# A change to a kernel

A Trainium2 kernel in Tile. Each change is traced through the code before it is run; then its result is given, and at the end why.

## The inputs

From the reference program:

~~~python
D_MODEL = 1024
BATCH = 1
SEQ = 512
DEPTH = 1
D_FF = 2816
A_WIDTH = 512
A_GROUPS = 8
A_GROUP_DIM = A_WIDTH // A_GROUPS
CHUNK = 128
B_HEADS = 8
B_QK_DIM = 64
B_V_DIM = 2 * B_QK_DIM
B_WIDTH = B_HEADS * B_V_DIM
ROPE_THETA = 500000.0
ROT_DIM = B_QK_DIM // 4
Q_BLOCK = 128
NORM_EPS = 1e-6
LN_EPS = 1e-5
COL_SIZES = (D_MODEL, D_MODEL, 2 * A_WIDTH,
             B_HEADS * 2 * B_QK_DIM, B_HEADS * 2 * B_QK_DIM, B_WIDTH)
IN_COLS = sum(COL_SIZES)
COL_SPLITS = tuple(int(c) for c in np.cumsum(COL_SIZES)[:-1])
_first_inputs = first_inputs
_narrow_inputs = first_inputs
D_SSM = 512
SSM_GROUP = 16
N_SSM_GROUPS = D_SSM // SSM_GROUP
SSM_STATE = 64
D_ATTN = D_MODEL - D_SSM
HEAD_DIM = 64
N_Q_HEADS = D_ATTN // HEAD_DIM
N_KV_HEADS = 2
Q_PER_KV = N_Q_HEADS // N_KV_HEADS
KV_DIM = N_KV_HEADS * HEAD_DIM
D_IN = D_SSM + D_ATTN + 2 * KV_DIM
WINDOW = 128
BLOCK = 128
N_BUCKETS = 32
MAX_DISTANCE = 128
CONV_WIDTH = 3
N_MOD = 6
EPS = 1e-6
NEG_INF = -1e30
def setup_inputs(seed=0):
    out = dict(first_inputs(seed))
    for name, value in second_inputs(seed + 1).items():
        if name != "x":
            out[name + "_2"] = value
    return out
def setup_inputs(seed=0):
    import zlib
    import numpy as np
    out = dict(_drawn_inputs(seed))
    spreads = {}
    factors = {'a_ln_gain': 4.415,
     'a_ln_bias': 4.485,
     'b_lambda_q1': 53.12,
     'norm1_w_2': 4.799,
     'lam_re_2': 64.0,
     'lam_im_2': 38.496,
     'log_dt_2': 45.56,
     'ssm_b_re_2': 48.976,
     'ssm_b_im_2': 52.64,
     'ssm_c_re_2': 53.52,
     'ssm_c_im_2': 51.296,
     'b_glu_2': 8.0,
     'q_norm_w_2': 8.0,
     'k_norm_w_2': 8.0,
     'sinks_2': 189.535,
     'out_norm_ssm_2': 6.604,
     'out_norm_attn_2': 6.439,
     'norm2_w_2': 4.353,
     'conv_b_2': 8.0}
    for name, (base, spread) in spreads.items():
        noise = np.random.default_rng([zlib.crc32(name.encode()), seed]).standard_normal(out[name].shape)
        drawn = base * np.exp(spread * noise) if base else spread * noise
        out[name] = jnp.asarray(drawn.astype(out[name].dtype))
    for name, factor in factors.items():
        out[name] = (out[name] * factor).astype(out[name].dtype)
    return out
~~~

## The kernel

This version passes the check below. Parts that the changes do not touch are left out, as marked.

~~~python
import math
from collections import deque
from contextlib import ExitStack
import numpy as np
import concourse.bass as bass
import concourse.tile as tile
from concourse import mybir
from concourse._compat import with_exitstack
from concourse.masks import make_identity
F32 = mybir.dt.float32
F32R = mybir.dt.float32r
I32 = mybir.dt.int32
# ... lines 13 to 17 left out
P = 128
S = 512
D = 1024
DFF = 2816
NFF = DFF // P
# ... lines 23 to 43 left out
def hybrid_blocks_kernel(ctx: ExitStack, tc: tile.TileContext, A: dict, out: bass.AP):
    nc = tc.nc
    A = {k: (v[0] if v.shape[0] == 1 and len(v.shape) > 1 else v) for k, v in A.items()}
# ... lines 47 to 50 left out
    rp = ctx.enter_context(tc.tile_pool(name="raw", bufs=3))
    wp = ctx.enter_context(tc.tile_pool(name="split", bufs=3))
# ... lines 53 to 55 left out
    V, SC, G, T = nc.vector, nc.scalar, nc.gpsimd, nc.tensor
    count = [0]
    def nm(s):
        count[0] += 1
        return f"{s}_{count[0]}"
    def slot(d=F32):
        n = nm("a")
        return apool.tile([P, 512], d, tag="a", name=n)
# ... lines 64 to 69 left out
    def const(shape, name, d=F32):
        return cp.tile(shape, d, tag=name, name=name)
    def dram(shape, name):
# ... lines 73 to 78 stand in the diff
            s.left, s.tiles = [], {}
# ... lines 80 to 92 stand in the diff
        def pump(s, most=3):
            while s.nraw < len(s.raws):
                src, (a, b), own = s.raws[s.nraw]
                if own is not None:
                    if s.first[s.nraw] > s.nsplit + own:
# ... lines 98 to 100 left out
                    s.tiles[s.nraw] = t
# ... lines 102 to 105 left out
                n = nm("raw")
                t = rp.tile([P, 2048], F32, tag="raw", name=n)
                v = t[:, : a * b].rearrange("p (a b) -> p a b", b=b)
                if isinstance(src, list):
                    n = a // len(src)
                    for i, part in enumerate(src):
                        nc.sync.dma_start(v[:, i] if n == 1 else v[:, n * i : n * i + n], part)
                else:
                    nc.sync.dma_start(v, src)
# ... lines 115 to 121 stand in the diff
            if any(r not in s.tiles for r in rids):
                s.finish()
            assert all(r in s.tiles for r in rids), (rid, s.nraw, s.live)
            raw = tuple(s.tiles[r] for r in rids) if several else s.tiles[rid]
            if fn is not None:
                fn(raw)
                s.ready[s.nsplit] = None
            else:
                v = view(raw)
                a, b = (4, 256) if isinstance(v, list) else (len(v), 512) if several else v.shape[1:]
                n = nm("w")
                hi = wp.tile([P, 1024], F32R, tag="hi", name=n + "h")
                lo = wp.tile([P, 1024], F32R, tag="lo", name=n + "l")
                hi = hi[:, : a * b].rearrange("p (a b) -> p a b", b=b)
                lo = lo[:, : a * b].rearrange("p (a b) -> p a b", b=b)
                if isinstance(v, list):
                    parts = [(q, *(t[:, :, P * g : P * g + P].rearrange("p k (j h) -> p k j h", j=8) for t in (hi, lo)))
                             for g, q in enumerate(v)]
                elif several:
                    parts = [(q, hi[:, i], lo[:, i]) for i, q in enumerate(v)]
# ... lines 142 to 146 left out
                def rest():
# ... lines 148 to 157 left out
        def used(s, rid):
            for r in rid if isinstance(rid, tuple) else (rid,):
                s.left[r] -= 1
                if s.left[r] == 0:
                    s.live -= s.raws[r][2] is None
                    del s.tiles[r]
            s.pump()
        def finish(s):
            while s.rest:
                s.rest.popleft()()
        def ahead(s, n=2):
            s.finish()
            while s.nsplit < len(s.units):
                have = sum(1 for i in range(s.ntaken, s.nsplit) if s.units[i][2] is None)
                if have >= n:
                    break
                s.split()
        def take(s, keep=2):
            while s.units[s.ntaken][2] is not None:
                if s.ntaken >= s.nsplit:
                    s.split()
                s.ntaken += 1
            if s.ntaken >= s.nsplit:
                s.split()
            s.finish()
# ... lines 183 to 190 stand in the diff
        return w[r0 : r0 + nk * P, c0 : c0 + nc_].rearrange("(k p) c -> p k c", p=P)
    def add_cols(w, c0, ncols, also=None, fillers=None):
        for c in range(c0, c0 + ncols, 256):
            r = ws.raw(kview(w, 0, 8, c, 256), (8, 256))
            for j in range(2):
                ws.unit(r, lambda t, j=j: t[:, :, j * P : (j + 1) * P],
                        also=also and not j and (lambda t, i=(c - c0) // 256: also(t, i)))
            if fillers:
                add_mod(fillers.popleft())
    def add_slab(w, c0, ncols=512, r0=0, nk=8, kpu=2, also=None):
        kpr = 2048 // ncols
        for k in range(0, nk, kpr):
            n = min(kpr, nk - k)
            r = ws.raw(kview(w, r0 + k * P, n, c0, ncols), (n, ncols))
            for j in range(0, n, kpu):
                ws.unit(r, lambda t, j=j: t[:, j : j + kpu, :], also=also and (lambda t, k=k, j=j: also(t[:, j : j + kpu], k + j)))
# ... lines 207 to 221 left out
    def add_pairs(wa, a0, wb, b0, fillers=(), start=False, also=None):
        fillers = deque(fillers)
        for p in range(NFF // 2):
            if start and p == 0:
                for j in range(2):
                    for w, c in ((wa, a0), (wb, b0)):
                        ws.unit(ws.raw(kview(w, 0, 8, c + j * P, P), (8, P)), lambda t: t)
                continue
            ra = ws.raw(kview(wa, 0, 8, a0 + p * 256, 256), (8, 256))
            rb = ws.raw(kview(wb, 0, 8, b0 + p * 256, 256), (8, 256))
            for j in range(2):
                for i, r in enumerate((ra, rb)):
                    ws.unit(r, lambda t, j=j: t[:, :, j * P : (j + 1) * P],
                            also=(lambda t, i=i: also(t, i)) if also and p == 0 and j == 1 else None)
            for _ in range(2):
                if fillers:
                    add_mod(fillers.popleft())
        return fillers
    def add_mod(it):
        cg, k = it
        r = ws.raw(A["w_mod_2"][k * P : (k + 1) * P, cg * 2048 : (cg + 1) * 2048].rearrange("p (a b) -> p a b", b=512), (4, 512))
        ws.unit(r, fn=lambda t, cg=cg, k=k: mod_step(t, cg, k))
    def add_down(w, fillers=()):
        fillers = deque(fillers)
        for r_ in range(2):
            for k in range(0, NFF, 4):
                n = min(4, NFF - k)
                r = ws.raw(kview(w, k * P, n, r_ * 512, 512), (n, 512))
                for j in range(0, n, 2):
                    ws.unit(r, lambda t, j=j: t[:, j : j + 2, :])
                if fillers:
# ... lines 253 to 258 stand in the diff
        def blk(r, c, j0, n):
            return v[r][:, j0 : j0 + n, c * 512 : c * 512 + 512]
        chunks = [(0, 4), (4, 4), (8, 3)]
        units = [(0, j, min(2, JP - j)) for j in range(0, JP, 2)]
        main = []
        for q in ORDER:
            add = {"q1": (0, 1), "q5": (1, 1), "q6": (1, 0)}.get(q)
# ... lines 266 to 281 stand in the diff
                        side_ids[j] = ids
                also = None
                if q == "q3":
                    also = lambda ts, js=js: [nc.gpsimd.dma_start(t, blk(0, 1, i, 1)[:, 0], accum_op=ALU.add) for t, i in zip(ts, js)]
                ws.unit(side_ids[j] if q == "q7" else ids, lambda ts: ts, also=also)
    side_ids = {}
    def pair_order(i):
        return ("q1", "q5", "q6", "q3", "q7", "q2", "q4") if i else ("q1", "q2", "q5", "q6", "q7", "q3", "q4")
    HALF = (NFF - 2) // 2
    GROUPS = HALF // 2
    class Sums:
        def __init__(s, name, w, c0):
            n = HALF * P
            s.blk = {(r, c): w[512 * r : 512 * r + 512, c0 + 2 * P + c * n : c0 + 2 * P + c * n + n] for r in range(2) for c in range(2)}
            s.t = {k: dram([512, n], f"{name}_t{k}") for k in range(1, 5)}
        def of(s, q):
            return {"q1": s.blk[0, 0], "q2": s.blk[1, 0], "q3": s.blk[1, 1], "q4": s.t[4], "q5": s.t[1], "q6": s.t[2], "q7": s.t[3]}[q]
        def phases(s):
            b, t = s.blk, s.t
            for adds, pairs in ((False, ((1, b[0, 0]), (3, b[1, 1]))), (True, ((1, b[0, 1]), (3, b[0, 1]))), (False, ((2, t[1]),)),
                                (True, ((2, b[1, 1]),)), (False, ((4, t[2]),)), (True, ((4, b[1, 0]),))):
                ops = []
                for to, src in pairs:
                    for r in range(0, 512, P):
                        if adds:
                            ops.append(lambda o=t[to][r : r + P], i=src[r : r + P]: nc.gpsimd.dma_start(o, i, accum_op=ALU.add))
                        else:
                            ops.append(lambda o=t[to][r : r + P], i=src[r : r + P]: nc.sync.dma_start(o, i))
                yield ops
    def sums_beside(*sums):
# ... lines 312 to 330 stand in the diff
    w_in = A["w_in"]
    add_cols(w_in, 2048, 512)
    for c0 in (2560, 3072, 3584, 4096, 4608, 5120, 5632):
        add_slab(w_in, c0)
        add_mod(mods.popleft())
    add_mod(mods.popleft())
# ... lines 337 to 339 left out
    add_cols(A["b_w_proj"], 0, 1024, fillers=mods)
    add_cols(A["w_out"], 0, 1024, fillers=mods)
    add_fast_pairs(gate2, A["ffn2_w_gate"], 0, up2, A["ffn2_w_up"], 0, mods)
    assert not mods
    add_down(A["ffn2_w_down"])
    add_slab(A["w_in_2"], 1024, 256, kpu=4, also=lambda v, k: shift_rows("kv", v, k, 0))
    for i in range(2):
        add_slab(A["w_in_2"], 512 + 256 * i, 256, kpu=4, also=lambda v, k, i=i: shift_rows(("q", i), v, k, 0))
    add_cols(A["w_in_2"], 0, 512, also=lambda v, i: shift_rows(("u", i), v, 0, 0))
    last = add_half(A["w_out_2"], 512, most=3)
# ... lines 350 to 356 stand in the diff
        ws.finish()
        for _ in range(n):
            while sides:
# ... lines 360 to 362 left out
                except StopIteration:
                    sides.popleft()
    def drain():
        while sides:
            tick()
# ... lines 368 to 384 left out
    def load_cols(specs, name, eng=nc.gpsimd):
        rows = slot()
        at, n = {}, 0
        for key, src, r, halves in specs:
# ... lines 389 to 417 left out
    first = load_cols([("ffn1_norm", rows_of("ffn1_norm"), 8, False)], "colsN", nc.sync)
# ... lines 419 to 426 left out
        for _ in range(n):
# ... lines 428 to 433 left out
    st = {}
    def mm(p, a, b, first, last):
        T.matmul(p, a, b, start=first, stop=last)
# ... lines 437 to 444 left out
    waiting = deque()
    def later(fn):
        waiting.append(fn)
        while len(waiting) > 1:
            waiting.popleft()()
    def flush():
        while waiting:
            waiting.popleft()()
    def sumsq(m, src, scale=1.0, before=None, eng=None):
# ... lines 454 to 457 left out
        SC.activation(q, src, AF.Square, scale=scale)
        def rest():
# ... lines 460 to 464 left out
    def new_x(m, gain, src, to, scale=1.0, eng=None):
        h, l = slot(F32R), slot(F32R)
        SC.activation(h, src, AF.Copy, scale=gain)
        to[0][m], to[1][m] = h, l
# ... lines 469 to 476 left out
        SC.activation(h, src, AF.Copy, scale=scale)
        V.scalar_tensor_tensor(l, src, scale, f32(h), ALU.mult, ALU.subtract)
        return h, l
    def steps(*fns):
        def gen():
            for f in fns:
                f()
                yield
        sides.append(gen())
    def nop():
# ... lines 487 to 510 left out
    def rsqrt_small(dst, src, scale, which=0):
        SC.activation(dst, src, AF.Sqrt, bias=eps_t[:, which : which + 1], scale=scale)
        V.reciprocal(dst, dst)
    def interleaved(pa, pb, wa, wb, hook, after=False):
# ... lines 515 to 526 left out
    def woven_pair(hook):
        wa, wb = ws.take(1), ws.take(1)
# ... lines 529 to 531 left out
    def pair_layer(n, done, ticks, last, begin=0, mid=None):
        for i in range(begin, n):
            if i == n - 1:
                last()
            if i == 0:
                wa = ws.take(0 if mid else 1)
                wb = ws.take(0 if mid else 1)
                pa, pb = ps(), ps()
                interleaved(pa, pb, wa, wb, mid)
                ws.ahead(2)
                tick(ticks)
            else:
                prs = []
                for _ in range(2):
                    w = ws.take()
                    p = ps()
                    for k in range(8):
                        mmw(p, w[0][:, k], w[1][:, k], xh[k], xl[k], k == 0, k == 7)
                        if k == 3:
                            ws.finish()
                            if ticks > 1:
                                tick()
                    prs.append(p)
                    tick(max(1, ticks - 1))
                pa, pb = prs
            done(i, pa, pb)
    def cols_layer(n, done, src_h, src_l, ticks=1, mid=None):
        for i in range(0, n, 2):
            pair = []
            if i == 0:
                wa = ws.take(1)
                wb = ws.take(1)
# ... lines 564 to 585 left out
    def slab_layer(done, ticks=1):
# ... lines 587 to 601 left out
    def half_layer(n, src_h, src_l, done, ticks=1, mid=None):
# ... lines 603 to 619 left out
    class Down:
        def __init__(s, hid):
            s.hid, s.parts = hid, {}
        def start(s):
            s.ahead(0, 0, 2)
        def ahead(s, rnd, k, n):
            for _ in range(n):
                if k >= NFF:
                    rnd, k = rnd + 1, 0
                if rnd < 2 and (rnd, k) not in s.parts:
                    s.parts[rnd, k] = split_act(s.hid[k])
                k += 1
    def down_layer(down, token_major, done, ticks=1):
        parts = down.parts
        for rnd in range(2):
            pt = [ps() for _ in range(4)]
            for u in range(NFF // 2):
                w = ws.take()
                down.ahead(rnd, 2 * u + 2, 4 if u == NFF // 2 - 1 else 2)
                order = [(kk, t) for kk in range(2) for t in range(4)]
                if u == NFF // 2 - 1:
                    order = [(kk, t) for t in range(4) for kk in range(2)]
                for kk, t in order:
                    k = 2 * u + kk
                    h, l = parts[rnd, k]
                    if token_major:
                        mmx(pt[t], h[:, t * P : (t + 1) * P], l[:, t * P : (t + 1) * P], w[0][:, kk], w[1][:, kk],
                            k == 0, k == NFF - 1)
                    else:
                        mmw(pt[t], w[0][:, kk, t * P : (t + 1) * P], w[1][:, kk, t * P : (t + 1) * P], h, l,
                            k == 0, k == NFF - 1)
                    if u == NFF // 2 - 1 and kk == 1:
                        done(rnd, t, pt[t])
                    if (kk, t) == order[3]:
                        ws.finish()
                del parts[rnd, 2 * u], parts[rnd, 2 * u + 1]
                tick(ticks)
    class FastPairs:
# ... lines 658 to 664 stand in the diff
                        10: [lambda: s.cut("q4")]}
        def source(s, q, k):
            t, at = {"q1": (s.x[k], 0), "q2": (s.x[k + 4], 0), "q4": (s.x[k + 4], 1), "q6": (s.x[k], 0), "q7": (s.x[k], 1),
                     "q5": (s.g[k], 1), "q3": (s.g[k], 0)}[q]
            return t[:, 256 * at : 256 * at + 256]
        def cut(s, q):
            for k in range(4):
                src = s.source(q, k)
                p = s.parts[q, k] = slot(F32R)
                SC.activation(p[:, :256], src, AF.Copy)
                s.half.append((p, src))
        def cut_rest(s):
            while s.half:
                p, src = s.half.popleft()
                V.tensor_tensor(p[:, 256:], src, f32(p[:, :256]), ALU.subtract)
# ... lines 680 to 685 left out
        def s2(s, k):
            e = s.x[k][:, :256]
            V.tensor_tensor(e, s.g[k][:, 256:], e, ALU.subtract)
# ... lines 689 to 691 left out
        def run(s, ticks, last):
            at = 0
            for i in range(GROUPS):
                bank, kept = {}, {}
                for q in pair_order(i):
                    for j in range(2):
# ... lines 698 to 700 left out
                        while s.late and s.late[0][0] <= at:
                            s.late.popleft()[1]()
                        small_work = s.beside.pop(at, [])
                        if q == "q2":
                            b = bank["x", j] = ps()
                        elif q in ("q1", "q5"):
                            b = bank["y" if q == "q1" else "z", j] = ps()
                        else:
                            b = bank["z" if q == "q3" else "y", j]
                        fresh = q in ("q1", "q2", "q5")
                        for f in small_work:
                            f()
                        for k in range(4):
                            for a in range(2):
                                p = s.parts[q, k]
                                h, l = p[:, :256], p[:, 256:]
                                wh, wl = w[0][:, 4 * a + k], w[1][:, 4 * a + k]
                                for n, (v, u) in enumerate(((wh, h), (wh, l), (wl, h))):
                                    T.matmul(b[:, 256 * a : 256 * a + 256], v, u, start=fresh and k == 0 and a == 0 and n == 0,
                                             stop=k == 3 and n == 2, skip_group_check=True)
                            if k == 1:
# ... lines 722 to 727 stand in the diff
            while s.late:
                s.late.popleft()[1]()
        def evict(s, at, i, q, j, b, kept):
            m = 2 + 2 * i + j
            def keep(key):
                def f():
                    o = kept[key, j] = slot()
                    SC.copy(o, b)
# ... lines 736 to 748 stand in the diff
                "q7": [out("q5", m + HALF, 1, ALU.subtract, True)], "q4": [last]}[q])
    def ffn(next_gain, ticks, mid=None, fast=None):
        hid = [None] * NFF if fast else []
# ... lines 752 to 757 left out
        def gate_up(i, pg, pu):
# ... lines 759 to 765 left out
            while held:
                gate_up_1(*held.pop(0))
        def gate_up_1(pg, pu):
# ... lines 769 to 771 left out
            SC.activation(g, g, AF.Silu)
            V.tensor_tensor(u, pu, r, ALU.mult)
            V.tensor_tensor(u, u, g, ALU.mult)
            hid.append(u)
        def first(k):
# ... lines 777 to 782 left out
        def normed(k):
            xn[k] = slot()
            V.scalar_tensor_tensor(xn[k], x[k], C[fast][:, k : k + 1], st["r"], ALU.mult, ALU.mult)
            if k == 3:
                layer.cut("q1")
            if k == 1:
# ... lines 789 to 795 stand in the diff
            SC.activation(o, t[:, :256], AF.Silu)
            def rest():
                V.tensor_tensor(o, t[:, 256:], o, ALU.mult)
            return rest
        down = Down(hid)
        if fast:
            xn = [None] * 8
            layer = FastPairs(xn, halves)
            pairs = [woven_pair(first), woven_pair(normed)]
            tick()
            def scaled(t):
                V.tensor_tensor(t[0], t[0], r, ALU.mult)
                SC.activation(t[0], t[0], AF.Silu)
                V.tensor_tensor(t[1], t[1], r, ALU.mult)
            r = st["r"]
            steps(*[nop] * 16)
            for i in range(2):
                t = [slot(), slot()]
                for o, p in zip(t, pairs[i]):
# ... lines 815 to 825 stand in the diff
        def done(rnd, t, p):
            m = 4 * rnd + t
            if m == 4:
                warm_sqrt()
            n = slot()
            V.scalar_tensor_tensor(n, p, 0.5, x[m], ALU.mult, ALU.add)
            x[m] = n
            new_x(m, C[next_gain][:, m : m + 1], n, (xh, xl))
            if m == 7:
                flush()
        down_layer(down, False, done)
# ... lines 837 to 842 left out
    def sin_cos(sin, cos, a):
        SC.activation(sin, a, AF.Sin)
        SC.activation(cos, a, AF.Abs)
        SC.activation(cos, cos, AF.Sin, scale=-1.0, bias=halfpi)
    E = {}
# ... lines 848 to 871 left out
        for key, g in (("q", gq), ("k", gk)):
# ... lines 873 to 918 left out
        for half in range(2):
# ... lines 920 to 922 left out
        for half in range(2):
# ... lines 924 to 943 left out
    def prep_cols():
# ... lines 945 to 955 left out
        cb = A["conv_b_2"].rearrange("(k p) -> k p", p=P)
# ... lines 957 to 960 left out
        for _ in range(16):
# ... lines 962 to 973 left out
    def prep_bias():
        rb = slot()
# ... lines 976 to 984 left out
        for b, lo, hi in t5_runs():
# ... lines 986 to 1078 left out
        for half in range(2):
# ... lines 1080 to 1187 left out
    modT = const([P, 48], "modT")
# ... lines 1189 to 1238 left out
    def shift_rows(key, v, k0, c, pool=True):
        if not pool:
            a = part[key] = slot()
            for k in range(8):
                if k:
                    V.scalar_tensor_tensor(a[:, 0:256], v[:, k], modT[:, c + k : c + k + 1], a[:, 0:256], ALU.mult, ALU.add)
                else:
                    V.tensor_scalar(a[:, 0:256], v[:, k], modT[:, c : c + 1], None, ALU.mult)
            return
        for k in range(k0, k0 + v.shape[1], 2):
            b = slot()
            G.tensor_tensor(b.rearrange("p (k c) -> p k c", c=256), v[:, k - k0 : k - k0 + 2],
                            modT[:, c + k : c + k + 2].unsqueeze(2).broadcast_to([P, 2, 256]), ALU.mult)
            if k == 0:
                part[key] = b
            else:
                G.tensor_tensor(part[key], part[key], b, ALU.add)
        if k == 6:
            G.tensor_tensor(part[key][:, 0:256], part[key][:, 0:256], part[key][:, 256:512], ALU.add)
# ... lines 1258 to 1269 left out
        SC.activation(xh[m], p, AF.Copy, scale=gain)
# ... lines 1271 to 1301 left out
    drain()
# ... lines 1303 to 1324 left out
        SC.activation(v, p, AF.Gelu, scale=rc[:, t : t + 1])
# ... lines 1326 to 1356 left out
    def qk_slab(which, half):
# ... lines 1358 to 1360 left out
        def done(t, p):
            z, q = slot(), slot()
            SC.activation(z, p, AF.Copy, scale=rc[:, t : t + 1])
            SC.activation(q, z, AF.Square)
            later(lambda: V.tensor_reduce(ssq[:, t], q.rearrange("p (h d) -> p h d", d=64), AX.X, ALU.add))
            zs.append(z)
# ... lines 1367 to 1376 left out
        def trans():
            dst = qT if which == "q" else kT
            col = E["gv"][:, 0:1] if which == "q" else E["gv"][:, 1:2]
# ... lines 1380 to 1409 left out
    for half in range(2):
        for h in range(4):
            vh[4 * half + h] = slot()
        def done(t, p, half=half):
            for h in range(4):
                o = vh[4 * half + h][:, t * P : (t + 1) * P]
                i = p[:, h * P : (h + 1) * P]
                if h % 2:
                    SC.activation(o, i, AF.Copy, scale=rc[:, t : t + 1])
                else:
                    V.tensor_scalar(o, i, rc[:, t : t + 1], None, ALU.mult)
        slab_layer(done, 2)
    drain()
# ... lines 1423 to 1499 left out
        for _, h in fin:
            finish(h)
            outs.append((0, h))
        for _ in range(4):
# ... lines 1504 to 1511 left out
    def gate(lst):
        def done(i, p):
            g = slot()
            V.tensor_tensor(g, p, r, ALU.mult)
            SC.activation(g, g, AF.Tanh, scale=0.5)
            lst.append(g)
        return done
# ... lines 1519 to 1522 left out
    cols_layer(8, gate(gb), xh, xl, 2)
    mh, ml = [None] * 8, [None] * 8
    def done_b(i, p):
# ... lines 1526 to 1528 left out
        SC.activation(h, gb[i], AF.Copy)
# ... lines 1530 to 1533 left out
    cols_layer(8, done_b, ybh, ybl, mid=lambda k: tick() if k < 7 else drain())
# ... lines 1535 to 1540 left out
        new_x(i, C["ffn2_norm"][:, i : i + 1], n, (xh, xl))
        if i == 7:
            flush()
# ... lines 1544 to 1549 stand in the diff
        h = slot()
        V.tensor_tensor(h, x[m], r, ALU.mult)
        a, b, l = slot(F32R), slot(), slot(F32R)
        SC.activation(a, h, AF.Identity, scale=scale[:, m : m + 1], bias=shift[:, m : m + 1])
        if m % 2:
            V.tensor_scalar(b, h, scale[:, m : m + 1], shift[:, m : m + 1], ALU.mult, ALU.add)
        else:
            SC.activation(b, h, AF.Identity, scale=scale[:, m : m + 1], bias=shift[:, m : m + 1])
        later(lambda: V.tensor_tensor(l, b, f32(a), ALU.subtract))
        st["h"][0].append(a)
        st["h"][1].append(l)
    def use_modulated():
        flush()
        xh[:], xl[:] = st["h"]
    u_d = dram([32, 16, 8, 64], "u_d")
    s5 = {}
    def load_s5(key, src, n):
        three = len(src.shape) == 3
        s5[key] = []
# ... lines 1569 to 1575 left out
    def slab256(done, by_k=False, mid=None):
# ... lines 1577 to 1645 left out
    qss, qz, q2 = {}, {}, [None] * 4
    def q_half(half):
        qss[half] = const([P, 4, 4], f"qss{half}")
        qz[half] = [slot(), slot()]
        def done(t, p):
            z = qz[half][t // 2][:, (t % 2) * 256 : (t % 2) * 256 + 256]
            V.scalar_tensor_tensor(z, p[:, 0:256], st["rc"][:, t : t + 1], qs[:, 256 * half : 256 * half + 256], ALU.mult, ALU.add)
            q = slot()
            SC.activation(q[:, 0:256], z, AF.Square)
            later(lambda: V.tensor_reduce(qss[half][:, t], heads_view(q, 4), AX.X, ALU.add))
# ... lines 1656 to 1692 left out
    def sc2(n, i):
        h0 = 4 * (i // 2) + i % 2
        rows = slice(64 * (i % 2), 64 * (i % 2) + 64)
        lo = 0 if n else P
# ... lines 1697 to 1713 left out
    def tr2(n, i):
# ... lines 1715 to 1718 left out
        lo = 0 if n else 1
# ... lines 1720 to 1727 left out
    def pv2(n, i):
# ... lines 1729 to 1732 left out
        lo = 0 if n else 1
# ... lines 1734 to 1773 left out
        for r_, key in ((0, "er"), (1, "ei")):
# ... lines 1775 to 1849 left out
    drain()
# ... lines 1851 to 1853 left out
    drain()
# ... lines 1855 to 1890 left out
    drain()
# ... lines 1892 to 1900 left out
    drain()
# ... lines 1902 to 1905 left out
        SC.activation(t, p, AF.Tanh, scale=0.5, bias=E["hb"][:, i : i + 1])
# ... lines 1907 to 1913 left out
    def done_o3(i, p):
# ... lines 1915 to 1919 left out
        while held:
            i, p = held.pop(0)
            t = slot()
            V.scalar_tensor_tensor(t, p, modT[:, 16 + i : 17 + i], st["rs"], ALU.mult, ALU.mult)
            V.tensor_tensor(t, t, x[i], ALU.add)
            x[i] = t
            new_x(i, E["scale2"][:, i : i + 1], t, (xh, xl), eng=G if i < 6 else V)
# ... lines 1927 to 1935 left out
    def x_tokens(cg, t):
        p = ps()
        for m in range(4):
            T.transpose(p[:, m * P : (m + 1) * P], x[4 * cg + m][:, t * P : (t + 1) * P], ident)
        xt[cg, t] = slot()
# ... lines 1941 to 1962 stand in the diff
        if k == 5:
            ws.finish()
        if k == 6:
            st["r"] = norm_rows(st["rc"])
# ... lines 1967 to 1995 stand in the diff
            V.tensor_tensor(g, e, o, ALU.subtract)
            V.tensor_tensor(e[:, 256:], e[:, :256], e[:, 256:], ALU.subtract)
            V.tensor_tensor(g[:, :256], g[:, 256:], g[:, :256], ALU.subtract)
        def begin(s, n):
            for _ in range(n):
                if not s.todo:
                    return
                q, j = s.todo.popleft()
                t, at = {"q1": (hid[2 * j], 0), "q5": (s.g[j], 1), "q6": (hid[2 * j], 0), "q3": (s.g[j], 0),
                         "q7": (hid[2 * j], 1), "q2": (hid[2 * j + 1], 0), "q4": (hid[2 * j + 1], 1)}[q]
                src = t[:, 256 * at : 256 * at + 256]
                p = slot(F32R)
                SC.activation(p[:, :256], src, AF.Copy)
                s.parts[q, j] = p
                s.half.append((p, src))
        def end(s):
            while s.half:
                p, src = s.half.popleft()
                V.tensor_tensor(p[:, 256:], src, f32(p[:, :256]), ALU.subtract)
        def ahead(s, n):
            s.begin(n)
            s.end()
        def run(s):
            bank = {k: [ps() for _ in range(2)] for k in ("y", "x", "z")}
            kept = {}
            late = deque()
# ... lines 2022 to 2036 left out
            def c12(t):
                o = kept["v"][t]
                V.tensor_tensor(o, bank["z"][t], o, ALU.subtract)
                put(0, t, 1, o)
            def c22(t):
                o = kept["q5"][t]
                V.tensor_tensor(o, o, bank["y"][t], ALU.subtract)
                put(1, t, 1, o)
            def c21(t):
                o = slot()
                V.tensor_tensor(o, bank["y"][t], E["g2"][0], ALU.mult)
                V.tensor_tensor(xt[0, 2 + t], xt[0, 2 + t], o, ALU.add)
            def s2(j):
                e = hid[2 * j][:, :256]
                V.tensor_tensor(e, s.g[j][:, 256:], e, ALU.subtract)
            for q in ORDER:
                b = {"q2": "x", "q4": "x", "q5": "z", "q3": "z"}.get(q, "y")
                if q == "q4":
                    bank["x"] = [ps() for _ in range(2)]
                banks = bank[b]
# ... lines 2057 to 2063 stand in the diff
                            late.popleft()()
                    order = [(i, t) for i in js for t in range(2)]
                    if j + 2 >= JP or (q == "q4" and j + 4 >= JP):
# ... lines 2067 to 2085 stand in the diff
                             "q2": [lambda: c11(0), lambda: c11(1)],
                             "q5": [lambda: keep("q5", "z")],
                             "q6": [lambda: keep("v", "y")],
                             "q3": [lambda: c12(0), lambda: c12(1)],
                             "q7": [lambda: c22(0), lambda: c22(1), lambda: c21(0), lambda: c21(1)],
                             "q4": []}[q])
            for t in range(2):
                o = slot()
                V.tensor_tensor(o, bank["x"][t], E["g2"][0], ALU.mult)
# ... lines 2095 to 2102 stand in the diff
        'b_lambda_q2', 'b_lambda_k2', 'b_subln', 'b_w_proj', 'w_out', 'ffn2_norm', 'ffn2_w_gate', 'ffn2_w_up',
        'ffn2_w_down', 'c_2', 'w_mod_2', 'b_mod_2', 'norm1_w_2', 'w_in_2', 'lam_re_2', 'lam_im_2', 'log_dt_2',
        'ssm_b_re_2', 'ssm_b_im_2', 'ssm_c_re_2', 'ssm_c_im_2', 'ssm_d_2', 'w_glu_2', 'b_glu_2', 'q_norm_w_2',
        'k_norm_w_2', 'rel_bias_2', 'sinks_2', 'out_norm_ssm_2', 'out_norm_attn_2', 'w_out_2', 'norm2_w_2',
        'w_up_2', 'conv_w_2', 'conv_b_2', 'w_down_2']
_OUTS = [((1, 512, 1024), 'float32')]
def kernel(**inputs):
# ... lines 2110 to 2121 left out
    for i, (shape, dtype) in enumerate(_OUTS):
# ... lines 2123 to 2129 left out
~~~

## The check

Each version is built for the chip and then run in the instruction-level simulator with its race detector on. The run must end, and the outputs must be finite and agree with the reference within bounds. A version can fail by a data race, a semaphore race, a deadlock, NaN or inf, wrong values, a read of memory that it has not written, or a refusal by the build. The simulator fills memory that was never written with NaN and refuses most reads of bytes that still belong to an earlier tile. Tile gives a tile its slot at its first write; tiles of one tag take their slots in the order in which the code first writes them, while other ready work may be reordered; a deadlock over slots is found when the kernel is built. The race detector takes semaphore waits and drains, with what follows from them, as order. Queue order serves between TensorE's matmuls and transposes, except in the row-tile case below; on another engine it does not order a compute instruction's write after an earlier compute instruction's read, whatever the distance. It also counts as data races, when nothing orders them, two engines on one PSUM bank and 32-partition quadrant, reads included; two matmuls from different row tiles of one tiling mode into one bank and quadrant; and two Pool instructions in which different Q7 cores both read or both write the same 16 partitions, the cores being counted from each operand's start partition. A wait on an engine's compute instruction covers its earlier compute instructions. Most reads of SBUF or PSUM bytes last written under another tensor's name are refused, padding included.

## Change 1, to the kernel above

~~~diff
--- before.py
+++ after.py
@@ -73,6 +73,11 @@
         return dp.tile(shape, F32, tag=name, name=name)
     def f32(t):
         return t.bitcast(F32)
+    class Tiles:
+        def __init__(s, tiles):
+            s.t = tiles
+        def __getitem__(s, at):
+            return s.t[at[1] // 4][:, at[1] % 4 * P : at[1] % 4 * P + P]
     class Stream:
         def __init__(s):
             s.raws, s.units, s.first = [], [], []
@@ -80,13 +85,16 @@
             s.nraw = s.nsplit = s.ntaken = s.live = 0
             s.ready = {}
             s.rest = deque()
-            s.beside, s.pace = deque(), 1
+            s.beside, s.pace, s.many = deque(), 1, 1
+            s.slow, s.begun = set(), {}
         def raw(s, src, shape, own=None):
             s.raws.append((src, shape, own))
             s.left.append(0)
             s.first.append(len(s.units))
             return len(s.raws) - 1
-        def unit(s, rid, view=None, fn=None, also=None):
+        def unit(s, rid, view=None, fn=None, also=None, slow=False):
+            if slow:
+                s.slow.add(len(s.units))
             s.units.append((rid, view, fn, also))
             for r in rid if isinstance(rid, tuple) else (rid,):
                 s.left[r] += 1
@@ -115,7 +123,24 @@
                 s.tiles[s.nraw] = v
                 s.live += 1
                 s.nraw += 1
+        def begin_slow(s, n):
+            rid, view, _, _ = s.units[n]
+            v = view(s.tiles[rid])
+            hi, lo = [slot(F32R) for _ in range(2)], [slot(F32R) for _ in range(2)]
+            for a in range(2):
+                h, l = (t[a].rearrange("p (k c) -> p k c", c=P) for t in (hi, lo))
+                SC.activation(h, v[:, 4 * a : 4 * a + 4], AF.Copy)
+                SC.activation(l, f32(h), AF.Copy, scale=-1.0)
+                nc.gpsimd.dma_start(l, v[:, 4 * a : 4 * a + 4], accum_op=ALU.add)
+            s.begun[n] = (Tiles(hi), Tiles(lo))
+            s.used(rid)
         def split(s):
+            if s.nsplit in s.slow:
+                if s.nsplit not in s.begun:
+                    s.begin_slow(s.nsplit)
+                s.ready[s.nsplit] = s.begun.pop(s.nsplit)
+                s.nsplit += 1
+                return
             rid, view, fn, also = s.units[s.nsplit]
             several = isinstance(rid, tuple)
             rids = rid if several else (rid,)
@@ -183,8 +208,11 @@
             w = s.ready.pop(s.ntaken)
             s.ntaken += 1
             s.ahead(keep)
-            if s.beside and s.ntaken % s.pace == 0:
-                s.beside.popleft()()
+            if s.nsplit in s.slow and s.nsplit not in s.begun and s.units[s.nsplit][0] in s.tiles:
+                s.begin_slow(s.nsplit)
+            if s.pace and s.ntaken % s.pace == 0:
+                for _ in range(min(s.many, len(s.beside))):
+                    s.beside.popleft()()
             return w
     ws = Stream()
     def kview(w, r0, nk, c0, nc_):
@@ -253,6 +281,7 @@
                     add_mod(fillers.popleft())
         assert not fillers
     JP = NFF // 2
+    JO = (0, 6, 1, 7, 2, 8, 3, 9, 4, 10, 5)
     ORDER = ("q1", "q2", "q5", "q6", "q3", "q7", "q4")
     def add_fast_down(w):
         v = w.rearrange("(j h p) c -> h p j c", h=2, p=P)
@@ -266,16 +295,17 @@
             if q in ("q1", "q5", "q6", "q4"):
                 for ci, (j0, n) in enumerate(chunks):
                     if q == "q1":
-                        main.append(ws.raw(blk(0, 0, j0, n), (n, 512)))
+                        main.append(ws.raw([blk(0, 0, i, 1)[:, 0] for i in JO[j0 : j0 + n]], (n, 512)))
                     for j in range(0, n, 2):
                         m = min(2, n - j)
                         ws.unit(main[ci], lambda t, j=j, m=m: t[:, j : j + m, :],
-                                also=(lambda t, a=add, j0=j0, n=n: nc.gpsimd.dma_start(t, blk(*a, j0, n), accum_op=ALU.add))
+                                also=(lambda t, a=add, j0=j0, n=n: [
+                                    nc.gpsimd.dma_start(t[:, i], blk(*a, JO[j0 + i], 1)[:, 0], accum_op=ALU.add) for i in range(n)])
                                 if add and j + m == n else None)
                 continue
             r, c = (1, 0) if q == "q2" else (1, 1)
             for j in range(0, JP, 2):
-                js = range(j, min(j + 2, JP))
+                js = JO[j : j + 2]
                 if q != "q7":
                     ids = tuple(ws.raw(blk(r, c, i, 1)[:, 0], (1, 512), 8 if q == "q2" else 12) for i in js)
                     if q == "q3":
@@ -312,19 +342,20 @@
         for ops in zip(*[x.phases() for x in sums]):
             for o in ops:
                 ws.beside.extend(o)
-    def add_fast_pairs(sa, wa, a0, sb, wb, b0, fillers=None):
+    def add_fast_pairs(sa, wa, a0, sb, wb, b0, fillers=None, also=None, slow=()):
         ra, rb = (ws.raw(kview(w, 0, 8, c, 256), (8, 256)) for w, c in ((wa, a0), (wb, b0)))
         for j in range(2):
-            for r in (ra, rb):
-                ws.unit(r, lambda t, j=j: t[:, :, j * P : (j + 1) * P])
+            for n, r in enumerate((ra, rb)):
+                ws.unit(r, lambda t, j=j: t[:, :, j * P : (j + 1) * P], also=(lambda t, n=n: also(t, n)) if also and j else None)
         for i in range(GROUPS):
             for q in pair_order(i):
                 r = ws.raw([kview(x.of(q), 0, 4, 256 * i, 256) for x in (sa, sb)], (8, 256))
                 for j in range(2):
-                    ws.unit(r, lambda t, j=j: t[:, :, j * P : (j + 1) * P])
+                    ws.unit(r, lambda t, j=j: t[:, :, j * P : (j + 1) * P], slow=j == 1 and q in slow)
                 if fillers and i and q in ("q1", "q5"):
                     add_mod(fillers.popleft())
     gate2, up2 = Sums("gate2", A["ffn2_w_gate"], 0), Sums("up2", A["ffn2_w_up"], 0)
+    val2, act2 = Sums("val2", A["w_up_2"], 0), Sums("act2", A["w_up_2"], DFF)
     mods = deque((cg, k) for cg in range(3) for k in range(8))
     add_pairs(A["ffn1_w_gate"], 0, A["ffn1_w_up"], 0, start=True)
     add_down(A["ffn1_w_down"])
@@ -350,7 +381,7 @@
     add_glu(A["w_glu_2"])
     last()
     add_half(A["w_out_2"], 0, mixed=True)
-    add_pairs(A["w_up_2"], 0, A["w_up_2"], DFF, also=lambda v, i: shift_rows(("up", i), v, 0, 24, i))
+    add_fast_pairs(val2, A["w_up_2"], 0, act2, A["w_up_2"], DFF, also=lambda v, i: shift_rows(("up", i), v, 0, 24, i), slow=("q5", "q3", "q2"))
     add_fast_down(A["w_down_2"])
     sides = deque()
     def tick(n=1):
@@ -658,7 +689,7 @@
         def __init__(s, xs, done):
             s.x, s.done = xs, done
             s.parts, s.half, s.g = {}, deque(), [None] * 4
-            s.late = deque()
+            s.late, s.queue = deque(), deque()
             each = lambda f: lambda: [f(k) for k in range(4)]
             s.beside = {0: [lambda: s.cut("q2")], 1: [each(s.diff)], 2: [lambda: s.cut("q5")], 3: [each(s.s3)],
                         4: [each(s.s2), lambda: s.cut("q6")], 6: [lambda: s.cut("q7")], 7: [each(s.s4)], 8: [lambda: s.cut("q3")],
@@ -722,6 +753,8 @@
                                 ws.finish()
                                 s.cut_rest()
                         s.evict(at, i, q, j, b, kept)
+                        if s.queue:
+                            s.queue.popleft()()
                         for _ in range(ticks):
                             tick()
                         at += 1
@@ -736,13 +769,14 @@
                 return f
             def out(key, m, half, op, rev=False):
                 def f():
-                    o = kept[key, j]
-                    V.tensor_tensor(o, *((o, b) if rev else (b, o)), op)
-                    rest = s.done(m, half, o)
-                    s.late.append((at + 2, rest))
+                    rest = s.done(m, half, b, kept[key, j], op, rev)
+                    if rest:
+                        s.late.append((at + 2, rest))
                 return f
             def last():
-                s.late.append((at + 2, s.done(m, 1, b)))
+                rest = s.done(m, 1, b)
+                if rest:
+                    s.late.append((at + 2, rest))
             s.late.extend((at + 1, f) for f in {
                 "q1": [keep("q1")], "q5": [keep("q5")], "q6": [keep("v")],
                 "q2": [out("q1", m, 0, ALU.add)], "q3": [out("v", m + HALF, 0, ALU.subtract)],
@@ -789,7 +823,10 @@
                 ws.finish()
             if k == 6:
                 layer.cut_rest()
-        def halves(m, half, t):
+        def halves(m, half, t, o=None, op=None, rev=False):
+            if o is not None:
+                V.tensor_tensor(o, *((o, t) if rev else (t, o)), op)
+                t = o
             if hid[m] is None:
                 hid[m] = slot()
             o = hid[m][:, 256 * half : 256 * half + 256]
@@ -815,11 +852,14 @@
                     SC.copy(o, p)
                 hid[i] = t[1]
                 steps(lambda t=t: scaled(t), nop, lambda t=t: V.tensor_tensor(t[1], t[1], t[0], ALU.mult))
+            ws.pace = 0
             layer.run(ticks, down.start)
+            ws.pace = 1
         else:
             def started(i, pg, pu):
                 if i == 7:
                     sums_beside(gate2, up2)
+                    sums_beside(val2, act2)
                 gate_up(i, pg, pu)
             pair_layer(NFF, started, ticks, down.start, mid=mid)
             ws.pace = 2
@@ -1544,6 +1584,7 @@
     cols_layer(8, done_o, mh, ml)
     ffn("scale1", 1, fast="ffn2_norm")
     drain()
+    ws.many = 3
     def modulated(m, r, scale, shift):
         if m == 0:
             st["h"] = ([], [])
@@ -1941,22 +1982,27 @@
         SC.copy(xt[cg, t], p)
     hid = [None] * NFF
     def done_up(i, pval, pgate):
-        if i == NFF - 1 and not down.first:
-            down.first.append(lambda: done_up(i, pval, pgate))
-            return
+        for f in conv(i, pval, pgate):
+            f()
+    def conv(i, pval, pgate):
         col = {w: (C[w][:, i : i + 1], C[w][:, i + NFF : i + NFF + 1]) for w in ("w0", "w1", "w2", "cb")}
-        v, g = slot(), slot()
-        SC.activation(g, pgate, AF.Identity, scale=col["w2"][1], bias=col["cb"][1])
-        SC.activation(v, pval, AF.Identity, scale=col["w2"][0], bias=col["cb"][0])
-        V.scalar_tensor_tensor(g[:, 1:], pgate[:, :511], col["w1"][1], g[:, 1:], ALU.mult, ALU.add)
-        V.scalar_tensor_tensor(g[:, 2:], pgate[:, :510], col["w0"][1], g[:, 2:], ALU.mult, ALU.add)
-        SC.activation(g, g, AF.Silu)
-        V.scalar_tensor_tensor(v[:, 1:], pval[:, :511], col["w1"][0], v[:, 1:], ALU.mult, ALU.add)
-        V.scalar_tensor_tensor(v[:, 2:], pval[:, :510], col["w0"][0], v[:, 2:], ALU.mult, ALU.add)
-        V.tensor_tensor(v, v, g, ALU.mult)
-        hid[i] = v
-        if i % 2:
-            down.sums(i // 2)
+        t = {}
+        def gate():
+            g = t["g"] = slot()
+            SC.activation(g, pgate, AF.Identity, scale=col["w2"][1], bias=col["cb"][1])
+            V.scalar_tensor_tensor(g[:, 1:], pgate[:, :511], col["w1"][1], g[:, 1:], ALU.mult, ALU.add)
+            V.scalar_tensor_tensor(g[:, 2:], pgate[:, :510], col["w0"][1], g[:, 2:], ALU.mult, ALU.add)
+            SC.activation(g, g, AF.Silu)
+        def value():
+            v, g = slot(), t["g"]
+            SC.activation(v, pval, AF.Identity, scale=col["w2"][0], bias=col["cb"][0])
+            V.scalar_tensor_tensor(v[:, 1:], pval[:, :511], col["w1"][0], v[:, 1:], ALU.mult, ALU.add)
+            V.scalar_tensor_tensor(v[:, 2:], pval[:, :510], col["w0"][0], v[:, 2:], ALU.mult, ALU.add)
+            V.tensor_tensor(v, v, g, ALU.mult)
+            hid[i] = v
+            if hid[i ^ 1] is not None:
+                down.sums(i // 2)
+        return gate, value
     def beside_first(k):
         if k == 4:
             st["rc"] = norm_begin(soon=True)
@@ -1967,29 +2013,54 @@
     def beside_second(k):
         if k == 1:
             ws.ahead(1)
-        modulated(k, st["r"], E["scale2"], modT[:, 24:32])
+        h, xn[k] = slot(), slot()
+        V.tensor_tensor(h, x[k], st["r"], ALU.mult)
+        SC.activation(xn[k], h, AF.Identity, scale=E["scale2"][:, k : k + 1], bias=modT[:, 24 + k : 25 + k])
+        if k == 4:
+            layer.cut("q1")
         if k == 6:
+            layer.cut_rest()
             pc = ps()
             for i in range(4):
                 mm(pc[:, i : i + 1], part["up", i % 2][:, i // 2 * P : i // 2 * P + P], ones[:, 0:1], True, True)
             st["shifts"] = const([P, 4], "shifts2")
             V.tensor_copy(st["shifts"], pc[:, 0:4])
+    vg = {}
+    def quadrant(m, half, p, o=None, op=None, rev=False):
+        second = m in vg
+        if not second:
+            vg[m] = (slot(), slot())
+        for a, d in enumerate(vg[m]):
+            d, q = d[:, 256 * half : 256 * half + 256], p[:, 256 * a : 256 * a + 256]
+            if o is None:
+                SC.copy(d, q)
+            else:
+                r = o[:, 256 * a : 256 * a + 256]
+                V.tensor_tensor(d, *((r, q) if rev else (q, r)), op)
+        if second:
+            layer.queue.extend(conv(m, *vg.pop(m)))
+    xn = [None] * 8
+    layer = FastPairs(xn, quadrant)
+    while ws.beside:
+        ws.beside.popleft()()
     pairs = [woven_pair(beside_first), woven_pair(beside_second)]
-    use_modulated()
-    def scaled(i):
+    for i in range(2):
         for j, p in enumerate(pairs[i]):
             t = slot()
-            V.tensor_tensor(t, p, st["r"], ALU.mult)
+            SC.copy(t, p)
+            pairs[i][j] = t
+    def scaled(i):
+        for j, t in enumerate(pairs[i]):
+            V.tensor_tensor(t, t, st["r"], ALU.mult)
             SC.activation(t, t, AF.Identity, bias=st["shifts"][:, 2 * i + j : 2 * i + j + 1])
-            pairs[i][j] = t
-    steps(lambda: scaled(0), lambda: scaled(1), nop, lambda: done_up(0, *pairs[0]), nop, lambda: done_up(1, *pairs[1]), nop, *[lambda cg=cg, t=t: x_tokens(cg, t) for cg in range(2) for t in range(4)],
+    steps(*[nop] * 14, lambda: scaled(0), nop, lambda: scaled(1), nop, lambda: done_up(0, *pairs[0]), nop, lambda: done_up(1, *pairs[1]), nop, *[lambda cg=cg, t=t: x_tokens(cg, t) for cg in range(2) for t in range(4)],
           *[lambda i=i: mod_rows(i) for i in range(2)])
     class FastDown:
         def __init__(s):
             s.g = {}
             s.parts = {}
             s.half, s.first = deque(), deque()
-            s.todo = deque((q, j) for q in ORDER for j in range(JP))
+            s.todo = deque((q, j) for q in ORDER for j in JO)
         def sums(s, j):
             e, o = hid[2 * j], hid[2 * j + 1]
             g = s.g[j] = slot()
@@ -2057,7 +2128,7 @@
                 fresh = q in ("q1", "q5", "q2", "q4")
                 for j in range(0, JP, 2):
                     w = ws.take()
-                    js = range(j, min(j + 2, JP))
+                    js = JO[j : j + 2]
                     s.begin(2)
                     for _ in range(2 if q == "q4" else 1):
                         if j >= 2 and late:
@@ -2067,19 +2138,18 @@
                         order = [(i, t) for t in range(2) for i in js]
                     for n, (i, t) in enumerate(order):
                         h, l = (s.parts[q, i][:, 256 * a + t * P : 256 * a + (t + 1) * P] for a in range(2))
-                        wh, wl = w[0][:, i - j], w[1][:, i - j]
+                        wh, wl = w[0][:, js.index(i)], w[1][:, js.index(i)]
                         for a, b, k in ((h, wh, 0), (h, wl, 1), (l, wh, 2)):
-                            T.matmul(banks[t], a, b, start=fresh and i == 0 and k == 0, stop=i == JP - 1 and k == 2,
+                            T.matmul(banks[t], a, b, start=fresh and i == JO[0] and k == 0, stop=i == JO[-1] and k == 2,
                                      skip_group_check=True)
                         if n == min(1, len(order) - 1):
                             ws.finish()
                             s.end()
-                            if s.first:
-                                s.first[0]()
-                                s.first.popleft()
+                            for _ in range(min(2, len(s.first))):
+                                s.first.popleft()()
                             if q in ("q2", "q5") and j < 6:
-                                for i2 in range(j, j + 2):
-                                    s2(i2 if q == "q2" else 6 + i2) if q == "q2" or 6 + i2 < JP else None
+                                for i2 in JO[j : j + 2] if q == "q2" else JO[6 + j : 8 + j]:
+                                    s2(i2)
                     for i in js:
                         del s.parts[q, i]
                 late.extend({"q1": [lambda: keep("q1", "y")],
@@ -2095,8 +2165,9 @@
                 V.tensor_tensor(o, o, xt[0, 2 + t], ALU.add)
                 nc.sync.dma_start(out[(2 + t) * P : (3 + t) * P, :512], o)
     down = FastDown()
-    pair_layer(NFF, done_up, 1, lambda: down.ahead(4), 2)
-    drain()
+    layer.run(1, drain)
+    down.ahead(4)
+    down.first.extend(layer.queue)
     down.run()
 _INS = ['x', 'positions', 'ffn1_norm', 'ffn1_w_gate', 'ffn1_w_up', 'ffn1_w_down', 'mix_norm', 'w_in', 'a_ln_gain',
         'a_ln_bias', 'a_w_s', 'a_b_s', 'a_w_proj', 'b_q_norm', 'b_k_norm', 'b_lambda_q1', 'b_lambda_k1',
~~~

### Trace

1. Hunks in order.
 - `Tiles` wraps two slots behind `w[0][:, i]`.
 - `Stream` gains `many`, `slow`, `begun`; `unit` gains `slow`.
 - `begin_slow`/`split`: four F32R slots of tag "a" per slow unit, two ACT copies and a Pool-queue accumulating DMA per half.
 - `take` starts a slow unit early and pops up to `many` from `beside`.
 - `JO` reorders down-projection rows: raws, units, `also` adds.
 - `add_fast_pairs` gains `also`, `slow`; `val2`, `act2` add DRAM tensors; `w_up_2` moves to it.
 - `FastPairs` gains `queue`; `done` takes the PSUM bank and the kept tile; `halves` does the combine.
 - `ws.pace = 0` around one run, `ws.many = 3` after it.
 - `conv` splits `done_up`; `beside_second` makes `xn`; `quadrant` collects; `scaled` works on SBUF copies.
 - `FastDown` follows `JO`; the tail runs `layer.run(1, drain)`.

2. `Tiles`: `w[0][:, 4 * a + k]` arrives as `at = (slice, 4a+k)`. Index 0 gives slot 0, columns 0:128; index 5 gives slot 1, columns 128:256; index 7 gives slot 1, columns 384:512. `begin_slow` writes `v[:, 4 * a : 4 * a + 4]` into slot a as `(k c)` with c=128, so all 512 columns are written and the indices match. Only `FastPairs.run` takes slow units.

3. Values of a slow unit: h is v rounded to F32R, l becomes -h, then `nc.gpsimd.dma_start(l, v[...], accum_op=ALU.add)` makes v-h. Is that DMA legal? Source F32, destination F32R, so it casts and accumulates. The Trainium skill says of the DMA engines that accumulate and cast each belong to GpSimd's software path, and that a float32r destination always casts; this one is issued there. It names no rule against both at once. Both sides are SBUF, 128 partitions, with 512-byte runs. Legal as far as stated, with some residue about the combination.

4. Ordering of that DMA: the accumulate reads l and writes it later. The ACT write of l precedes it in the trace and the matmuls follow it; Tile gives both edges. The raw tile is released only after the DMA, one of its readers, even though `s.used(rid)` runs at trace time.

5. Can `s.tiles[rid]` be missing? The slow unit is j=1 of a raw whose j=0 was split immediately before. `left` starts at 2, and the pending `rest` or `begin_slow` each takes one, so the raw is present until both are done. In `take`, `s.nsplit in s.slow` guards the index and the presence of the raw is tested. `begun.pop` then gives each pair once. Closed.

6. Is a sum read before it is written? `Sums` yields 8+8+4+4+4+4 = 32 operations; val2 and act2 add 64 behind the 64 of gate2 and up2. The earlier ones are popped at the same takes as before, one at a time. With `pace` 0 none go out in the ffn2 run; later ones leave in threes, and `while ws.beside` empties the rest before `woven_pair`. The first raw that reads a t tensor is q5, the fifth raw of the section (two starting raws, q1, q2, q5). Raw has 3 buffers, and none of the section's units has been consumed when the loop empties `beside`. Reads therefore follow writes in the trace.

7. Column ranges: act2 starts at 2816+256 and ends at 2816+256+2560 = 5632, the edge of `w_up_2`. Blocks m=2..11 are c=0 and 12..21 are c=1, matching `m` and `m + HALF`.

8. Value and gate sides: the raw lists (val2, act2) four k each, so a=0 is value and a=1 gate in the bank. `quadrant` writes `vg[m][a]` from `256 * a`, then `conv(m, *vg.pop(m))` receives (value, gate). Each m is called twice: m at q2 (half 0) and q4 (half 1), m+HALF at q3 and q7. In group 0 q7 precedes q3, and `second` does not depend on the order. Each `V.tensor_tensor` has one PSUM input, b, and one SBUF input.

9. Does a bank get overwritten before `quadrant` reads it? A callback runs at `at + 1`, as before. Group 4: q7 at 64, 65 is read at 65, 66; q4 into bank y starts at 68. q4 of a group at 12, 13 is read at 13 and at 14, before the next `ps()`. Tile orders the engines on the bank. Closed. `rest` is None here, and `if rest` covers it.

10. What remains in `queue`? Two entries per m, one popped per step, 8 per 14 steps. Group 4: gate20 at 65, value20 at 66, gate21 at 67, value21 at 68, gate10 at 69. After the loop `late` adds block 11, leaving value10, gate11, value11. These go to `down.first`. `down.ahead(4)` needs hid[0], hid[12], hid[2], hid[14], all present.

11. Does `FastDown` reach hid[10] too early? Its q1 entry is the eleventh. Begun counts are 4, then 6, 8, 10, 12 on takes 1 to 4, so it starts on take 4. value10 runs in take 1, value11 (and `sums(5)`) in take 2. hid[20], the tenth, was set during the run. `hid[i ^ 1]` makes `sums` run once per pair whichever block lands last.

12. s2 under `JO`: q2 covers JO[0:6], q5 covers JO[6:12], eleven in all. By q5's third take 4+2·15 = 34 parts have begun: 33 for q1, q2, q5 and one of q6, j=0, whose s2 ran in q2. Every q1 part was cut before its s2. Closed.

13. `JO` weights: chunks start at 0, 4, 8, all even, so position pairs match `JO[j : j + 2]`; `js.index(i)` picks the column. For q1 lists `n == 1` takes `v[:, i]` with [P,512] parts. The adds use `JO[j0 + i]` alike. `start` fires for i=0, first on each bank; `stop` for i=5, the last.

14. `beside_second`: xn[k] is x·r·scale2 + shift, complete for k=0..3 when `cut("q1")` runs at k=4; xn[7] is done before `run` cuts q2. `use_modulated` also flushed `waiting`, but the new body adds nothing through `later`. `pairs` are copied out of PSUM, and `scaled` uses `st["shifts"]`, written at k=6. `steps` has about 32 entries against 70 ticks, and `drain` clears any rest.

15. Slots of tag "a" are the open question: does the run hold more than the pool? Near step 57: parts 28, hid about 18, `down.g` 9, xt 8, kept 2, vg and conv about 6, slow weights 4 to 8, so roughly 75 to 80. In ffn2 the passing run holds 28+22+8 plus kept tiles, roughly 65 to 70. The pool's `bufs` is left out, so the total cannot be compared. The raw and split pools take 48 KiB of about 208 KiB, so up to 80 slots could exist less constants. The margin may be thin; from step 58 the last group frees parts as it goes. The 14 `nop`s delay scaled copies and x_tokens rather than removing them.

16. PSUM count: six banks per group plus one for x_tokens, each transposed and copied at once, fits 8. `down.run` opens six after the run's banks are read, and the leftover conv work reads only SBUF.

17. Weighing: every index, order and first-write check closed. The riskiest new access is the accumulating DMA onto l, closed by the ACT write before it and Tile's edges (step 4). The remaining doubts are slot pressure in step 15, which would appear as a deadlock at build, then the F32R accumulate as a build refusal. Neither follows from printed lines, so the forecast is a pass.

Verdict before the run: it passes the check (chance of passing: 64 in 100).

### Result

The version passed the check. It also gave the right result on a Trainium2 chip.

## Why change 1 passed

A near version read memory that it had not written, or went out of bounds:

~~~text
RuntimeError: Attempt to read data for sbuf tensor a_2164_13789 (id: 1981) accessed memory that's potentially conflicting with
  - a_2102_13395 (line 63, id: 1919)
~~~

From that version to this one:

~~~diff
--- before.py
+++ after.py
@@ -2028,5 +2028,6 @@
     vg = {}
     def quadrant(m, half, p, o=None, op=None, rev=False):
-        if m not in vg:
+        second = m in vg
+        if not second:
             vg[m] = (slot(), slot())
         for a, d in enumerate(vg[m]):
@@ -2037,5 +2038,5 @@
                 r = o[:, 256 * a : 256 * a + 256]
                 V.tensor_tensor(d, *((r, q) if rev else (q, r)), op)
-        if half:
+        if second:
             layer.queue.extend(conv(m, *vg.pop(m)))
     xn = [None] * 8
~~~

The riskiest place is `quadrant`, which gathers two half-width results per block and then hands the pair to `conv`.

For i = 0, `pair_order` returns `("q1", "q2", "q5", "q6", "q7", "q3", "q4")`. `"q7"` calls `out` with half 1 and `"q3"` with half 0, both for `m + HALF`. So blocks 12 and 13 receive columns 256:512 first. In groups 1 to 4 `"q3"` comes first, and `"q2"` always precedes `"q4"`.

The near version tested `if half:`. At q7 of group 0 it popped the pair and queued `conv` with columns 0:256 unwritten. The later q3 call then opened a fresh pair that nothing popped. `conv` reads the full width in `SC.activation(g, pgate, ...)`.

The slots of tag "a" are reused, so the unwritten half still holds an earlier tile's bytes. That fits the refusal: a read of `a_2164_13789` conflicts with `a_2102_13395`. The message does not say which tiles these are; the first is likely a `vg` tile of block 12.

`second = m in vg` with `if second:` queues `conv` only after both halves, in either order. The deciding rule, that most reads of bytes last written under another tensor's name are refused, comes from the check and the message.

The trace in hindsight. Step 8 decided it: "`second` does not depend on the order", with q7 before q3 in group 0. That is the very line the near version lacked, though step 17 ranked the accumulating DMA as riskier.

Step 6 is false in "later ones leave in threes". `ws.many = 3` is set after `ffn("scale1", 1, fast="ffn2_norm")` and `drain()`, so the 22 takes of that block's down layer pop at most one each. The closing loop still empties the rest, so its finding stands.

Step 15 rested on the left-out `bufs` and guessed tile counts. The build settles that no slot deadlock occurs. The chip run settles step 3's doubt over cast with accumulate for this kernel.

To carry over. When halves of one tile arrive through callbacks whose order differs between groups, check each order by hand, and check that the full-width reader is released by the arrival of both halves and not by which half arrives.
